# A change to a kernel

A Trainium2 kernel in raw Bass. Each change is traced through the code before it is run; then its result is given, and at the end why.

## The inputs

From the reference program:

~~~python
D_MODEL = 1024
BATCH = 1
SEQ = 1024
DEPTH = 2
DEC_BATCH = 8
DEC_SEQ = 16
PAST_LEN = 1024
CHUNK = 64
Q_BLOCK = 128
N_EVEN = (DEPTH + 1) // 2
N_ODD = DEPTH // 2
DN_ALPHA = (2.0 * DEPTH) ** 0.25
DN_BETA = (8.0 * DEPTH) ** -0.25
LN_EPS = 1e-5
NORM_EPS = 1e-6
ROPE_THETA = 500000.0
MLA_HEADS = 8
MLA_Q_LORA = 256
MLA_KV_LORA = 256
MLA_NOPE = 64
MLA_ROPE = 32
MLA_V = 64
MLA_SCALE = (MLA_NOPE + MLA_ROPE) ** -0.5
RET_HEADS = 8
RET_DK = 64
RET_DV = 64
RET_THETA = 10000.0
GLA_HEADS = 4
GLA_DK = 64
GLA_DV = 128
GLA_LOW_RANK = 16
GLA_GATE_NORM = 16.0
SWA_HEADS = 8
SWA_KV_HEADS = 2
SWA_GROUP = SWA_HEADS // SWA_KV_HEADS
SWA_HD = 64
WINDOW = 128
WINDOW_CHUNKS = WINDOW // CHUNK
SWA_ROT = SWA_HD // 4
SWA_SCALE = SWA_HD ** -0.5
D_FF = 2816
CONV_W = 3
EVEN_SIZES = (MLA_Q_LORA, MLA_KV_LORA, MLA_ROPE, RET_HEADS * RET_DK, RET_HEADS * RET_DK, RET_HEADS * RET_DV, RET_HEADS * RET_DV)
IN_EVEN = sum(EVEN_SIZES)
IN_ODD = sum(ODD_SIZES)
~~~

The reference program's inputs, by name, type and shape:

~~~text
x_prompt: float32 [1, 1024, 1024]
x_sample: float32 [8, 16, 1024]
cache_mla_ckv: float32 [1, 8, 1024, 256]
cache_mla_kpe: float32 [1, 8, 1024, 32]
state_ret: float32 [1, 8, 8, 64, 64]
state_gla: float32 [1, 8, 4, 64, 128]
cache_swa_k: float32 [1, 8, 128, 2, 64]
cache_swa_v: float32 [1, 8, 128, 2, 64]
state_ffn_conv: float32 [2, 8, 2, 5632]
w_in_even: float32 [1, 1024, 2592]
mla_q_norm: float32 [1, 256]
mla_w_uq: float32 [1, 256, 768]
mla_kv_norm: float32 [1, 256]
mla_w_ukv: float32 [1, 256, 1024]
ret_norm: float32 [1, 512]
w_out_even: float32 [1, 1024, 1024]
w_in_odd: float32 [1, 1024, 2320]
gla_w_a2: float32 [1, 16, 256]
gla_b_a: float32 [1, 256]
gla_norm: float32 [1, 512]
swa_sinks: float32 [1, 8]
w_out_odd: float32 [1, 1024, 1024]
ffn_w_up: float32 [2, 1024, 5632]
ffn_conv_w: float32 [2, 3, 5632]
ffn_conv_b: float32 [2, 5632]
ffn_w_down: float32 [2, 2816, 1024]
ln_mix_g: float32 [2, 1024]
ln_mix_b: float32 [2, 1024]
ln_ffn_g: float32 [2, 1024]
ln_ffn_b: float32 [2, 1024]
~~~

## The kernel

This version passes the check below. Parts that the changes do not touch are left out, as marked.

~~~python
from contextlib import contextmanager
import numpy as np
import concourse.bass as bass
from concourse import mybir
F = mybir.dt.float32
R = mybir.dt.float32r
ACT = mybir.ActivationFunctionType
ALU = mybir.AluOpType
AX = mybir.AxisListType
P = 128
D = 1024
KD = D // P
SEQ = 1024
TP = SEQ // P
NT = TP + 1
TOK = NT * P
NB = 8
ST = 16
# ... lines 19 to 21 left out
NORM_EPS = 1e-6
# ... lines 23 to 25 left out
HD = 64
FF = 2816
NJ = FF // P
GRP = 384
# ... lines 30 to 33 left out
        self.eng, self.sem, self.done, self.n, self.i, self.per = eng, sem, 0, 0, None, 0
# ... lines 35 to 39 left out
    def loop(self, count, per):
        self.done, self.n, self.per = self.done + self.n, 0, per
        with self.eng.Fori(0, count) as i:
            self.i = i
            yield i
        assert self.n == per, (str(self.sem), "links in a turn:", self.n)
        self.done, self.n, self.i = self.done + count * per, 0, None
class Ctx:
    def __init__(self, nc, A):
        self.nc, self.A = nc, A
    def sb(self, name, shape, dt=F):
        return self.nc.alloc_sbuf_tensor(name, shape, dt)
    def sem(self, name):
        return self.nc.alloc_semaphore(name=name)
def one(ap, i):
    return ap[bass.ds(i, 1)].squeeze(0)
class Split:
    def __init__(self, c, name, n, width, src, ring=4):
        self.c, self.n, self.width, self.src, self.ring = c, n, width, src, ring
        self.raw = c.sb(name + "_raw", [P, ring, width])
        self.hi = c.sb(name + "_hi", [P, n, width], R)
        self.lo = c.sb(name + "_lo", [P, n, width], R)
        self.ld = [c.sem(f"{name}_loaded{s}") for s in range(ring)]
        self.w_hi = c.sem(name + "_hi_done")
        self.w_split = [c.sem(f"{name}_split_{e}") for e in ("pool", "dve")]
    def load(self, sp, i=0):
        for k in range(self.n):
            sp.wait_ge(self.w_split[k % 2], i * (self.n // 2) + k // 2 + 1)
            sp.dma_start(self.raw[:, k % self.ring, :], self.src(i, k)).then_inc(self.ld[k % self.ring], 16)
    def make_hi(self, act, i=0, ks=None):
        for k in ks or range(self.n):
            act.wait_ge(self.ld[k % self.ring], i * (self.n // self.ring) * 16 + (k // self.ring + 1) * 16)
            self.c.nc.scalar.activation(self.hi[:, k, :], self.raw[:, k % self.ring, :], ACT.Copy).then_inc(self.w_hi, 1)
    def free_slots(self, pool):
        for split in self.w_split:
            pool.sem_inc(split, self.ring // 2)
    def make_lo(self, eng, ops, half, i=0):
        for k in range(half, self.n, 2):
            eng.wait_ge(self.w_hi, i * self.n + k + 1)
            ops.tensor_tensor(self.lo[:, k, :], self.raw[:, k % self.ring, :],
                              self.hi[:, k, :].bitcast(F), ALU.subtract).then_inc(self.w_split[half], 1)
    def wait(self, pe, k, i=0):
        pe.wait_ge(self.w_split[k % 2], i * (self.n // 2) + k // 2 + 1 + self.ring // 2)
def mm3(nc, out, a, b, first, last):
    nc.tensor.matmul(out, a[0], b[0], start=first, stop=False)
    nc.tensor.matmul(out, a[0], b[1], start=False, stop=False)
    return nc.tensor.matmul(out, a[1], b[0], start=False, stop=last)
def project_tile(c, pe, w, t, out, cols, i=0):
    for k in range(KD):
        if t == 0:
            w.wait(pe, k, i)
        xs = slice(t * P, (t + 1) * P)
        last = mm3(c.nc, out, (c.xTh[:, k, xs], c.xTl[:, k, xs]), (w.hi[:, k, cols], w.lo[:, k, cols]),
                   k == 0, k == KD - 1)
    return last
def phase_start(c):
    nc, A = c.nc, c.A
    ld, hi, ms = c.sem("start_loaded"), c.sem("start_hi"), c.sem("start_done")
    raw = c.XM
# ... lines 99 to 121 left out
    nc, A, PS = c.nc, c.A, c.PS
# ... lines 123 to 126 left out
    nrm = c.sb("lat_norm", [P, 512])
    tmp = c.sb("kpe_tmp", [P, GRP])
    prj, ev, tr, tev, kp = (c.sem("lat_" + s) for s in ("projected", "evacuated", "transposed", "latT_ready", "kpe_projected"))
    rs_in, rs_out, nd, ld, outs, dch, ach = (c.sem("lat_" + s) for s in
                                       ("squares", "rstd", "normed", "consts", "stored", "dve", "act"))
# ... lines 132 to 207 left out
    link(nc.vector.tensor_reduce(out=mx, in_=scores, axis=AX.X, op=ALU.max))
    return nc.vector.tensor_scalar(nm, mx, -scale, None, ALU.mult)
def phase_mla_prompt(c, M):
    nc, A, PS = c.nc, c.A, c.PS
# ... lines 212 to 224 left out
    (wvl, wla, wlb, vp, vr, prj, ca, cd, kcp, ap_, ar, sc, nms, ex, tr, ptd, pta, pv, ow, dch) = (c.sem("mla_" + s) for s in names)
# ... lines 226 to 235 left out
    with nc.Block() as block:
# ... lines 237 to 252 left out
        def _(pe):
# ... lines 254 to 261 left out
            with pe.Fori(0, MLA_H // 2) as r:
# ... lines 263 to 298 left out
                def transposes(u):
                    pe.wait_ge(ex, U * r + u + 1)
                    if u:
                        evacuated(u - 1)
                    for b in range(u % TP + 1):
                        last = nc.tensor.transpose(PS[:, 4 + b // 4, tok(b % 4)], Pb[:, u % 2, tok(b)], c.ident[:])
                    last.then_inc(tr, 1)
                def values(u):
                    x, i = u // TP, u % TP
                    pe.wait_ge(ow, U * r + u + 1)
                    for b in range(i + 1):
                        last = nc.tensor.matmul(PS[:, 6, 0:64], PTs[:, u % 2, b, :], V[:, b, bass.ds((2 * r + x) * 64, 64)],
                                                start=b == 0, stop=b == i)
                    last.then_inc(pv, 1)
# ... lines 313 to 375 left out
        def _(dve):
            link = Chain(dve, dch)
            nc.vector.tensor_copy(KTb[64:96, :], M.KT[64:96, 0:SEQ]).then_inc(kcp, 1)
            with link.loop(MLA_H // 2, 78) as r:
                def chunk(x, n):
                    g = CHUNKS[n]
                    dve.wait_ge(prj, 10 * r + 5 * x + n + 1)
                    xs = slice(g * GRP, (g + 1) * GRP)
# ... lines 384 to 415 left out
def phase_mla_sample(c, M):
    nc, A, PS = c.nc, c.A, c.PS
    NK = PAST // P + 1
# ... lines 419 to 430 left out
    (kl0, kl1, ol_, vl, qd, sc, nms, ex, tr, pt, pv, orr, otr, otd, uv, dch) = (c.sem("ms_" + s) for s in names)
    rcd = c.sem("ms_reciprocal")
    kl = (kl0, kl1)
    scored = PS[:, 0:3, :].rearrange("p b n -> p (b n)")[:, 0:NK * P]
# ... lines 435 to 447 left out
    with nc.Block() as block:
# ... lines 449 to 457 left out
        def _(sp):
            sp.dma_start(M.KT[96:97, 0:NB * P], A["mla_own"]).then_inc(ol_, 16)
            def load(b, s):
                sp.dma_start(ckvT[:, s], one(A["c_ckvT"], b)).then_inc(kl[s], 16)
                sp.dma_start(kpeT[s][64:96, 0:PAST], one(A["c_kpeT"], b)).then_inc(kl[s], 16)
# ... lines 463 to 509 left out
        def _(act):
            def step(b, s, now, last1, last2):
                if now:
                    act.wait_ge(nms, b + 1)
                    nc.scalar.activation(Pb[:, s, :], scored, ACT.Exp, bias=nm[:, s:s + 1], scale=MLA_SCALE, accum_out=rs[:, s:s + 1]).then_inc(ex, 1)
                if last1:
                    act.wait_ge(tr, b)
                    nc.scalar.activation(PTs[:, 1 - s, 4:NK, :], PS[:, 4:6, :].rearrange("p b n -> p (b n)")[:, 0:(NK - 4) * P]
                                         .rearrange("p (b n) -> p b n", n=P), ACT.Copy).then_inc(pt, 1)
# ... lines 519 to 526 left out
        def _(dve):
            def prepare(b, s):
# ... lines 529 to 531 left out
                nc.vector.tensor_copy(qpb[64:96, s, :].rearrange("p (h t) -> p h t", h=MLA_H),
                                      M.qpe[64:96, :, bass.ds(b * ST, ST)]).then_inc(qd, 1)
            def step(b, s, now, last1, last2):
                if now:
                    dve.wait_ge(sc, b + 1)
                    nc.vector.tensor_reduce(out=mx[:, s:s + 1], in_=scored, axis=AX.X, op=ALU.max).then_inc(dch, 1)
                    dve.wait_ge(dch, b + 1)
                    nc.vector.tensor_scalar(nm[:, s:s + 1], mx[:, s:s + 1], -MLA_SCALE, None, ALU.mult).then_inc(nms, 1)
                    if not isinstance(b, int) or b + 1 < NB:
                        prepare(b + 1, 1 - s)
                if last2:
                    dve.wait_ge(pv, b - 1)
                    dve.wait_ge(rcd, b - 1)
                    dve.wait_ge(otr, b - 1)
                    nc.vector.tensor_scalar(ol[:], PS[:, 6, 0:256], ri[:, s:s + 1], None, ALU.mult).then_inc(orr, 1)
                if last1:
                    dve.wait_ge(tr, b)
# ... lines 549 to 552 left out
            prepare(0, 0)
            slots(dve, step)
            dve.wait_ge(uv, 1)
            nc.vector.tensor_copy(c.XM[:, TP, 0:512], PS[:, 0, :])
def phase_linear(c, ret, G=None):
    nc, A, PS = c.nc, c.A, c.PS
    tag = "ret" if ret else "gla"
# ... lines 560 to 576 stand in the diff
    vm = c.sb(tag + "_vm", [P, NB, P])
    squares = c.sb(tag + "_squares", [P, NT * P])
    st = c.sb(tag + "_stat", [P, NT * HH])
    nrm = c.sb(tag + "_normw", [P, 512])
    if ret:
# ... lines 582 to 822 stand in the diff
    gaT = c.sb("gaT", [32, TOK])
    wa = c.sb("w_a2", [17, 256])
    g = c.sb("g_log", [P, NT, 256])
    a = c.sb("g_abs", [P, NT, 256])
    names = ("consts", "projected", "gaT_ready", "ones", "logits", "gates", "sums", "sum_read", "steps", "dve", "act", "x")
    (cl, prj, gr, on, lg, gt, su, srd, dn, dch, ach, _) = (c.sem("gate_" + s) for s in names)
    with nc.Block() as block:
        @block.sync
        def _(sp):
            sp.dma_start(wa[:], A["w_a2b"]).then_inc(cl, 16)
            w.load(sp)
            sp.wait_ge(cl, 16)
        @block.gpsimd
        def _(pool):
            w.free_slots(pool)
            w.make_lo(pool, nc.gpsimd, 0)
            nc.gpsimd.memset(gaT[:], 1.0).then_inc(on, 1)
        @block.tensor
        def _(pe):
            for q in range(3):
                xs = slice(q * GRP, (q + 1) * GRP)
                for k in range(KD):
                    w.wait(pe, k)
                    last = mm3(nc, PS[:, q, 0:GRP], (w.hi[:, k, :], w.lo[:, k, :]), (c.xTh[:, k, xs], c.xTl[:, k, xs]), k == 0, k == KD - 1)
                last.then_inc(prj, 1)
            pe.wait_ge(cl, 16)
# ... lines 849 to 867 left out
        def _(act):
            w.make_hi(act)
            act.wait_ge(on, 1)
            for q in range(3):
                act.wait_ge(prj, q + 1)
                nc.scalar.activation(gaT[0:16, q * GRP:(q + 1) * GRP], PS[0:16, q, 0:GRP], ACT.Copy).then_inc(gr, 1)
            act.wait_ge(lg, 1)
            af = a[:].rearrange("p t n -> p (t n)")
            nc.scalar.activation(af, lgp, ACT.Abs).then_inc(ach, 1)
            act.wait_ge(ach, 1)
            nc.scalar.activation(af, af, ACT.Exp, scale=-1.0).then_inc(ach, 1)
# ... lines 879 to 881 left out
            eB = G.eB[:].rearrange("p t n -> p (t n)")
            eN = G.eN[:].rearrange("p t n -> p (t n)")
# ... lines 884 to 902 left out
def phase_swa(c):
    nc, A, PS = c.nc, c.A, c.PS
    W = 384
    NK = NB + 1
    w = Split(c, "swaw", KD, 2 * W, lambda i, k: A["w_swa"][k])
    qk = c.sb("swa_qk", [P, 3, 320])
# ... lines 909 to 917 left out
    ta = c.sb("swa_ta", [P, 5, 16])
    tb = c.sb("swa_tb", [P, 5, 16])
# ... lines 920 to 923 left out
    (cl, chl, prj, qkr, vr, tr, qkT, sc, nms, ex, ptt, ptr, pta, pv, ow, outs, dch, cpy, ko) = (c.sem("swa_" + s) for s in names)
# ... lines 925 to 930 left out
    with nc.Block() as block:
# ... lines 932 to 954 left out
        def _(pe):
            with pe.Fori(0, 2) as i:
                def project(t):
                    xs = slice(t * P, (t + 1) * P)
                    for k in range(KD):
                        if t == 0:
                            w.wait(pe, k)
                        rhs = tuple(part[:, k, bass.ds(i * W, W)] for part in (w.hi, w.lo))
                        last = mm3(nc, PS[:, t % 2, 0:W], (c.xTh[:, k, xs], c.xTl[:, k, xs]), rhs, k == 0, k == KD - 1)
                    last.then_inc(prj, 1)
                def transposes(t):
                    pe.wait_ge(qkr, 9 * i + t + 1)
                    pe.wait_ge(qkT, 9 * i + t + 1)
                    for q in range(2):
                        nc.tensor.transpose(PS[:, 2, q * P:(q + 1) * P], qk[:, t % 3, q * P:(q + 1) * P], c.ident[:])
                    last = nc.tensor.transpose(PS[0:64, 3, 0:P], qk[:, t % 3, 256:320], c.ident[:])
                    last.then_inc(tr, 1)
                def scores(t):
                    pe.wait_ge(qkT, 9 * i + t + 2)
                    for h in range(4):
                        o = PS[:, 4 + h // 2, (h % 2) * 256:(h % 2) * 256 + 256]
                        keys = KT[0:HD + 4, max(t - 1, 0) * P:(t + 1) * P]
                        last = nc.tensor.matmul(o[:, 0:P] if t == 0 else o, QT[0:HD + 4, slot(t), h, :], keys, start=True, stop=True,
                                                skip_group_check=True)
                    last.then_inc(sc, 1)
# ... lines 980 to 989 left out
                def values(t):
                    nb = 1 if t == 0 else 2
                    pe.wait_ge(ptr, UN * i + t + 1)
                    pe.wait_ge(vr, 9 * i + t + 1)
                    for h in range(4):
                        for b in range(nb):
                            last = nc.tensor.matmul(PS[:, 6, h * 64:(h + 1) * 64], PTs[:, t % 2, h * nb + b, :], v[:, t - nb + 1 + b, :],
                                                    start=b == 0, stop=b == nb - 1, skip_group_check=True)
                    last.then_inc(pv, 1)
# ... lines 999 to 1171 left out
        self.ep, self.var, self.std, self.rs, self.nd, self.gd, self.xr = (c.sem(tag + s) for s in names)
# ... lines 1173 to 1206 left out
    nc, A, PS = c.nc, c.A, c.PS
# ... lines 1208 to 1215 left out
    (gl, xl, xu, mt, mh, ml, om, xt, xh, xlo, dch) = (c.sem(tag + s) for s in names)
# ... lines 1217 to 1328 left out
def phase_ffn(c, layer):
    nc, A, PS = c.nc, c.A, c.PS
# ... lines 1331 to 1347 left out
    (cl, la, lb, ld, uh, us, dh, dsp, um, ur, c0, cvd, hl, sk, si, gr, ghd, gs, dm, ad, outs, dch) = (c.sem(tag + s) for s in names)
# ... lines 1349 to 1362 left out
    with nc.Block() as block:
# ... lines 1364 to 1409 left out
        def _(pe):
            def up(j):
                for ab in range(2):
                    pe.wait_ge(us, 2 * j + ab + 1)
                    for q in range(3):
                        ge(pe, ur, 6 * j + 3 * ab + q - 2)
                        xs = slice(q * GRP, (q + 1) * GRP)
# ... lines 1417 to 1478 left out
        def _(dve):
# ... lines 1480 to 1486 left out
            def gate(j):
                dve.wait_ge(si, j + 1)
                dve.wait_ge(cvd, 2 * j + 2)
                ge(dve, gs, j)
                nc.vector.tensor_tensor(gf[:, 0:SEQ], cv[:, 0, 2:US], cv[:, 1, 2:US], ALU.mult)
                new_a, new_b = (cv[:, ab, US:].rearrange("p (b t) -> p b t", b=NB)[:, :, 2:] for ab in range(2))
                nc.vector.tensor_tensor(gf[:, SEQ:].rearrange("p (b t) -> p b t", b=NB), new_a, new_b, ALU.mult).then_inc(gr, 1)
            def add(j, t, par):
# ... lines 1495 to 1518 left out
def phase_ffn_norm(c, layer):
    nc, A, PS = c.nc, c.A, c.PS
# ... lines 1521 to 1524 left out
    (cl, xt, xh, xlo, dch, outs) = (c.sem(tag + s) for s in names)
    dst = A["x1"] if layer == 0 else A["o_y"]
# ... lines 1527 to 1582 left out
def build(nc, A, mask_columns, stages=99):
    c = Ctx(nc, A)
    c.at = mask_columns
    c.xTh = c.sb("xT_hi", [P, KD, TOK], R)
    c.xTl = c.sb("xT_lo", [P, KD, TOK], R)
    c.XM = c.sb("x_or_mix", [P, NT, D])
    c.ident = c.sb("ident", [P, P])
    c.PS = nc.alloc_psum_tensor("psum", [P, 8, 512], F)
# ... lines 1591 to 1618 left out
    if stages > 7:
        with nc.cleanup_on_exit():
            G = Bag()
# ... lines 1622 to 1637 left out
def constants():
    tok = np.arange(P)
# ... lines 1640 to 1643 left out
    tri = (tok[:, None] <= tok[None, :]).astype(np.float32)
# ... lines 1645 to 1654 left out
    for group, members in groups.items():
        rows = max(m[n].shape[0] for n in members)
        parts, at = [], 0
        for n in members:
            full = np.zeros((rows, m[n].shape[1]), np.float32)
            full[:m[n].shape[0]] = m[n]
            cols[n] = at
            at += full.shape[1]
            parts.append(full)
        out[group] = np.concatenate(parts, 1)
    qr = np.zeros((8, 3, 4, P))
    kr = np.zeros((8, NT, P))
    for e in range(2):
        for half in range(2):
            qr[2 * e + half, e] = tok // 64 == half
# ... lines 1670 to 1674 left out
    out["swa_c_rows"] = NEG * (np.arange(NB)[:, None] != np.repeat(np.arange(NB), P)[None, :])
    cos, sin = rope_angles(pos, ROPE, 500000.0)
    out["kpe_tab"] = np.concatenate([cos.T, cos.T, -sin.T, sin.T], 0)
    tiles = lambda a: np.ascontiguousarray(a.reshape(NT, P, -1).transpose(1, 0, 2))
    cos, sin = rope_angles(pos, HD, 10000.0)
    out["ret_cos"] = tiles(np.concatenate([cos, cos], 1))
    out["ret_sin"] = tiles(np.concatenate([-sin, sin], 1))
    cos, sin = rope_angles(pos, HD // 4, 500000.0)
# ... lines 1683 to 1698 stand in the diff
    out = {}
    xs = np.concatenate([f["x_prompt"].reshape(SEQ, D), f["x_sample"].reshape(P, D)])
    out["x_in"] = xs.reshape(NT, P, D)
    out["xT"] = xs.T.reshape(KD, P, TOK).transpose(1, 0, 2).reshape(P, KD * TOK)
    we = f["w_in_even"][0]
    kpe = we[:, 512:544]
    sw = np.concatenate([kpe[:, 16:], kpe[:, :16]], 1)
    out["w_lat"] = np.concatenate([we[:, :512], kpe, sw, kpe, sw], 1).reshape(KD, P, 640)
    parts = [we[:, 544 + 512 * n:544 + 512 * (n + 1)].reshape(D, 4, P) for n in range(4)]
    out["w_ret"] = np.stack(parts, 2).transpose(1, 0, 2, 3).reshape(4, KD, P, 512)
# ... lines 1709 to 1720 left out
    out["state_ret"] = f["state_ret"][0]
# ... lines 1722 to 1758 left out
def returned(o):
# ... lines 1760 to 1763 left out
    kv = []
# ... lines 1765 to 1769 left out
    kp, ks, vp, vs = kv
# ... lines 1771 to 1775 left out
def kernel(**inputs):
# ... lines 1777 to 1781 left out
    A = {n[3:]: nc.dram_tensor(n, a.shape, mybir.dt.from_np(a.dtype), kind="ExternalInput").ap() for n, a in arrays.items()}
    for n, shape in OUTPUTS.items():
        A[n] = nc.dram_tensor(n, shape, F, kind="ExternalOutput").ap()
    A["x1"] = nc.dram_tensor("x_between_layers", (NT, P, D), F, kind="Internal").ap()
# ... lines 1786 to 1788 left out
~~~

## The check

Each version is built for the chip and then run in the instruction-level simulator with its race detector on. The run must end, and the outputs must be finite and agree with the reference within bounds. A version can fail by a data race, a semaphore race, a deadlock, NaN or inf, wrong values, a read of memory that it has not written, or a refusal by the build. The simulator fills memory that was never written with NaN and refuses most reads of bytes that still belong to an earlier tile.

## Change 1, to the kernel above

~~~diff
--- before.py
+++ after.py
@@ -560,17 +560,17 @@
     DK = P if ret else 64
     HH = 2 if ret else 1
     W = 2 * DK + 2 * P
-    w = Split(c, tag + "w", KD, W, lambda i, k: one(A["w_" + tag], i)[k] if not isinstance(i, int) else A["w_" + tag][i, k])
+    w = Split(c, tag + "w", KD, W, lambda i, k: A["w_" + tag][i, k])
     qk = c.sb(tag + "_qk", [P, 3, 2 * DK])
     vz = c.sb(tag + "_v", [P, 4, HH * P])
-    def values(t):
-        return vz[:, t % 4, :].rearrange("p (b d) -> p b d", d=64)[:, 0::3, :] if ret else vz[:, t % 4, :]
-    sg = c.sb(tag + "_gate", [P, NT, P])
+    base = 512 if ret else 0
+    def values(n):
+        return vz[:, n % 4, :].rearrange("p (b d) -> p b d", d=64)[:, 0::3, :] if ret else vz[:, n % 4, :]
+    sg = c.sb(tag + "_gate", [P, 2, NT, P])
     QK = c.sb(tag + "_qkT", [DK, 3, 2, P])
     PT = c.sb(tag + "_pT", [P, 2, HH, P])
     S = c.sb(tag + "_state", [DK, 3, P])
     tS = c.sb(tag + "_kv", [DK, P])
-    os_ = c.sb(tag + "_o", [P, NT, P])
     S0 = c.sb(tag + "_s0", [DK, NB, P])
     SN = c.sb(tag + "_s1", [DK, NB, P])
     Qm = c.sb(tag + "_qTm", [DK, NB, P])
@@ -582,241 +582,306 @@
         rC = c.sb("ret_cos", [P, NT, HD])
         rS = c.sb("ret_sin", [P, NT, HD])
         rp = c.sb("ret_pow", [P, 2, 4 * 4])
-        rG = c.sb("ret_decay", [P, 4, 2, P])
+        rG = c.sb("ret_decay", [P, 4, 2])
+        blk = c.sb("ret_blocks", [P, P])
         ta = c.sb("ret_ta", [P, 4, HD])
         tb = c.sb("ret_tb", [P, 4, HD])
     else:
         Sc = c.sb("gla_sc", [DK, 2, P])
-    names = ("consts", "projected", "qk_ready", "vg_ready", "transposed", "qkT_ready", "scored", "pT_ready", "kv_done", "state_ready",
-             "pv_done", "o_ready", "stats", "rstd", "turn_done", "vm_ready", "s0_loaded", "stored", "s1_ready", "dve", "act", "qm_zero", "s0_free", "sc_ready")
-    (cl, prj, qkr, vgr, tr, qkT, sc, ptr, kv, sr, pv, orr, sti, sto, td, vmr, s0l, outs, s1r, dch, ach, qz, s0f, scr) = (c.sem(f"{tag}_{s}") for s in names)
+    names = ("consts", "projected", "chunk_used", "qk_ready", "vg_ready", "transposed", "qkT_ready", "scored", "pT_ready", "kv_done", "state_ready",
+             "pv_done", "o_ready", "stats", "rstd", "turn_done", "vm_ready", "s0_loaded", "stored", "s1_ready", "dve", "act", "zeroed", "s0_used", "sc_ready")
+    (cl, prj, cu, qkr, vgr, tr, qkT, sc, ptr, kv, sr, pv, orr, sti, sto, td, vmr, s0l, outs, s1r, dch, ach, qz, s0u, scr) = (c.sem(f"{tag}_{s}") for s in names)
     TURNS = 4
+    TILES = TURNS * NT
     N_OUT = 4 if ret else 2
     tri = c.masks[:, c.at["TRI"]:c.at["TRI"] + P]
     tris = c.masks[:, c.at["TRIS"]:c.at["TRIS"] + P]
     with nc.Block() as block:
         @block.sync
         def _(sp):
+            w.load(sp, 0)
             sp.dma_start(nrm[:], A[tag + "_norm"].partition_broadcast(P)).then_inc(cl, 16)
             if ret:
                 sp.dma_start(rC[:], A["ret_cos"]).then_inc(cl, 16)
                 sp.dma_start(rS[:], A["ret_sin"]).then_inc(cl, 16)
                 sp.dma_start(rp[:], A["ret_pow"]).then_inc(cl, 16)
                 sp.dma_start(rG[:], A["ret_decay"]).then_inc(cl, 16)
-            with sp.Fori(0, TURNS) as i:
-                w.load(sp, i)
-            sp.wait_ge(outs, 16 * N_OUT * TURNS + 1)
+                sp.dma_start(blk[:], A["ret_blocks"]).then_inc(cl, 16)
+            sp.wait_ge(qz, 1)
+            for i in range(TURNS):
+                if i:
+                    sp.wait_ge(s0u, i)
+                if ret:
+                    for h in range(2):
+                        sp.dma_start(S0[64 * h:64 * h + 64, :, 64 * h:64 * h + 64],
+                                     A["state_ret"][:, 2 * i + h].rearrange("b k v -> k b v")).then_inc(s0l, 16)
+                else:
+                    sp.dma_start(S0[:], A["state_gla"][:, i].rearrange("b k v -> k b v")).then_inc(s0l, 16)
+                if i + 1 < TURNS:
+                    w.load(sp, i + 1)
+                sp.wait_ge(sr, 9 * i + 9)
+                if ret:
+                    for h in range(2):
+                        sp.dma_start(A["o_ret_p"][2 * i + h], S[64 * h:64 * h + 64, TP % 3, 64 * h:64 * h + 64]).then_inc(outs, 16)
+                else:
+                    sp.dma_start(A["o_gla_p"][i], S[:, TP % 3, :]).then_inc(outs, 16)
+                sp.wait_ge(s1r, i + 1)
+                if ret:
+                    for h in range(2):
+                        sp.dma_start(A["o_ret_s"][:, 2 * i + h].rearrange("b k v -> k b v"),
+                                     SN[64 * h:64 * h + 64, :, 64 * h:64 * h + 64]).then_inc(outs, 16)
+                else:
+                    sp.dma_start(A["o_gla_s"][:, i].rearrange("b k v -> k b v"), SN[:]).then_inc(outs, 16)
+            sp.wait_ge(outs, 16 * N_OUT * TURNS)
         @block.gpsimd
         def _(pool):
-            for started in (prj, td, s0f, qkT, ptr, orr, outs):
-                pool.sem_inc(started, 1)
+            w.free_slots(pool)
             nc.gpsimd.memset(S0[:], 0.0)
             nc.gpsimd.memset(vz[:], 0.0)
             nc.gpsimd.memset(Qm[:], 0.0).then_inc(qz, 1)
-            w.free_slots(pool)
-            with pool.Fori(0, TURNS) as i:
-                w.make_lo(pool, nc.gpsimd, 0, i)
+            w.make_lo(pool, nc.gpsimd, 0, 0)
+            for i in range(TURNS):
+                if i + 1 < TURNS:
+                    w.make_lo(pool, nc.gpsimd, 0, i + 1)
                 pool.wait_ge(vgr, 9 * i + 9)
                 for b in range(NB):
                     dst = vm[:, b, :].rearrange("p (h d) -> p h d", h=2) if ret else vm[:, b, :]
                     own = c.masks[:, c.at["OWN8"] + b:c.at["OWN8"] + b + 1]
                     own = own.unsqueeze(2).broadcast_to([P, 2, 64]) if ret else own.broadcast_to([P, P])
-                    last = nc.gpsimd.tensor_tensor(dst, values(TP), own, ALU.mult)
+                    last = nc.gpsimd.tensor_tensor(dst, values(9 * i + TP), own, ALU.mult)
                 last.then_inc(vmr, 1)
         @block.tensor
         def _(pe):
-            with pe.Fori(0, TURNS) as i:
-                def transposes(t):
-                    pe.wait_ge(qkr, 9 * i + t + 1)
-                    pe.wait_ge(qkT, 9 * i + t + 1)
-                    for q in range(HH):
-                        last = nc.tensor.transpose(PS[:, 2, q * P:(q + 1) * P], qk[:, t % 3, q * P:(q + 1) * P], c.ident[:])
-                    last.then_inc(tr, 1)
-                def scores(t):
-                    pe.wait_ge(qkT, 9 * i + t + 2)
-                    pe.wait_ge(ptr, 9 * i + t + 1)
-                    for h in range(HH):
-                        r = slice(64 * h, 64 * h + 64)
-                        last = nc.tensor.matmul(PS[:, 3 + h, 0:P], QK[r, t % 3, 1, :], QK[r, t % 3, 0, :], start=True, stop=True)
-                    last.then_inc(sc, 1)
-                    pe.wait_ge(vgr, 9 * i + t + 1)
-                    kt = qk[:, t % 3, DK:2 * DK]
-                    if t < TP:
-                        pe.wait_ge(sr, 9 * i + t + 1 if t else 9 * i + 1)
-                        nc.tensor.matmul(PS[0:DK, 6, 0:P], kt, values(t), start=True, stop=True).then_inc(kv, 1)
+            def project(n):
+                i, t = n // NT, n % NT
+                xs = slice(t * P, (t + 1) * P)
+                if n >= 2:
+                    pe.wait_ge(qkr, n - 1)
+                    pe.wait_ge(vgr, n - 1)
+                for k in range(KD):
+                    if t == 0:
+                        w.wait(pe, k, i)
+                    last = mm3(nc, PS[:, n % 2, 0:W], (c.xTh[:, k, xs], c.xTl[:, k, xs]), (w.hi[:, k, :], w.lo[:, k, :]),
+                               k == 0, k == KD - 1)
+                    if t == TP and k < KD - 1:
+                        last.then_inc(cu, 1)
+                last.then_inc(prj, 1)
+            def transposes(n):
+                pe.wait_ge(qkr, n + 1)
+                if n:
+                    pe.wait_ge(qkT, n)
+                for q in range(HH):
+                    last = nc.tensor.transpose(PS[:, 2, q * P:(q + 1) * P], qk[:, n % 3, q * P:(q + 1) * P], c.ident[:])
+                last.then_inc(tr, 1)
+            def scores(n):
+                i, t = n // NT, n % NT
+                pe.wait_ge(qkT, n + 1)
+                if n:
+                    pe.wait_ge(ptr, n)
+                for h in range(HH):
+                    r = slice(64 * h, 64 * h + 64)
+                    last = nc.tensor.matmul(PS[:, 3 + h, 0:P], QK[r, n % 3, 1, :], QK[r, n % 3, 0, :], start=True, stop=True)
+                last.then_inc(sc, 1)
+                pe.wait_ge(vgr, n + 1)
+                kt = qk[:, n % 3, DK:2 * DK]
+                if t < TP:
+                    pe.wait_ge(sr, n + 1)
+                    nc.tensor.matmul(PS[0:DK, 6, 0:P], kt, values(n), start=True, stop=True).then_inc(kv, 1)
+                else:
+                    pe.wait_ge(vmr, i + 1)
+                    pe.wait_ge(sr, n + 1)
+                    for g in range(2):
+                        last = nc.tensor.matmul(PS[0:DK, 6 + g, :], kt, vm[:, 4 * g:4 * g + 4, :].rearrange("p b v -> p (b v)"),
+                                                start=True, stop=True)
+                    last.then_inc(kv, 1)
+            def outputs(n):
+                i, t = n // NT, n % NT
+                pe.wait_ge(ptr, n + 1)
+                if n:
+                    pe.wait_ge(orr, n)
+                if t < TP:
+                    if ret:
+                        nc.tensor.matmul(PS[:, 5, 0:P], QK[:, n % 3, 0, :], S[:, n % 3, :], start=True, stop=False)
                     else:
-                        pe.wait_ge(vmr, i + 1)
-                        pe.wait_ge(sr, 9 * i + 9)
-                        for g in range(2):
-                            last = nc.tensor.matmul(PS[0:DK, 6 + g, :], kt, vm[:, 4 * g:4 * g + 4, :].rearrange("p b v -> p (b v)"),
-                                                    start=True, stop=True)
-                        last.then_inc(kv, 1)
-                def outputs(t):
-                    pe.wait_ge(ptr, 9 * i + t + 2)
-                    pe.wait_ge(orr, 9 * i + t + 1)
-                    if t < TP:
-                        if ret:
-                            nc.tensor.matmul(PS[:, 5, 0:P], QK[:, t % 3, 0, :], S[:, t % 3, :], start=True, stop=False)
-                        else:
-                            pe.wait_ge(scr, 8 * i + t + 1)
-                            nc.tensor.matmul(PS[:, 5, 0:P], QK[:, t % 3, 0, :], Sc[:, t % 2, :], start=True, stop=False)
-                    else:
-                        pe.wait_ge(s0l, 16 * HH * (i + 1))
-                        for b in range(NB):
-                            nc.tensor.matmul(PS[:, 5, 0:P], Qm[:, b, :], S0[:, b, :], start=b == 0, stop=False)
-                    for h in range(HH):
-                        last = nc.tensor.matmul(PS[:, 5, 0:P], PT[:, t % 2, h, :], vz[:, t % 4, h * P:(h + 1) * P],
-                                                start=False, stop=h == HH - 1)
-                    last.then_inc(pv, 1)
-                for s in range(NT + 3):
-                    if s < NT:
-                        if s >= 2:
-                            pe.wait_ge(qkr, 9 * i + s - 1)
-                            pe.wait_ge(vgr, 9 * i + s - 1)
-                        project_tile(c, pe, w, s, PS[:, s % 2, 0:W], slice(0, W), i).then_inc(prj, 1)
-                    if 0 <= s - 1 < NT:
-                        transposes(s - 1)
-                    if 0 <= s - 2 < NT:
-                        scores(s - 2)
-                    if 0 <= s - 3 < NT:
-                        outputs(s - 3)
+                        pe.wait_ge(scr, TP * i + t + 1)
+                        nc.tensor.matmul(PS[:, 5, 0:P], QK[:, n % 3, 0, :], Sc[:, n % 2, :], start=True, stop=False)
+                else:
+                    pe.wait_ge(s0l, 16 * HH * (i + 1))
+                    for b in range(NB):
+                        nc.tensor.matmul(PS[:, 5, 0:P], Qm[:, b, :], S0[:, b, :], start=b == 0, stop=False)
+                for h in range(HH):
+                    last = nc.tensor.matmul(PS[:, 5, 0:P], PT[:, n % 2, h, :], vz[:, n % 4, h * P:(h + 1) * P],
+                                            start=False, stop=h == HH - 1)
+                last.then_inc(pv, 1)
+            pe.wait_ge(qz, 1)
+            for s in range(TILES + 3):
+                if s < TILES:
+                    project(s)
+                if 0 <= s - 1 < TILES:
+                    transposes(s - 1)
+                if 0 <= s - 2 < TILES:
+                    scores(s - 2)
+                if 0 <= s - 3 < TILES:
+                    outputs(s - 3)
         @block.scalar
         def _(act):
-            act.wait_ge(qz, 1)
-            with act.Fori(0, TURNS) as i:
-                act.wait_ge(prj, 9 * i + 1)
-                w.make_hi(act, i)
-                act.wait_ge(s0f, i + 1)
-                if ret:
-                    for h in range(2):
-                        act.dma_start(S0[64 * h:64 * h + 64, :, 64 * h:64 * h + 64],
-                                      A["state_ret"][:, bass.ds(2 * i + h, 1)].squeeze(1).rearrange("b k v -> k b v")).then_inc(s0l, 16)
-                else:
-                    act.dma_start(S0[:], A["state_gla"][:, bass.ds(i, 1)].squeeze(1).rearrange("b k v -> k b v")).then_inc(s0l, 16)
-                act.wait_ge(td, i + 1)
-                for s in range(NT + 3):
-                    if s < NT:
-                        act.wait_ge(prj, 9 * i + s + 2)
-                        src = PS[:, s % 2, 2 * DK:2 * DK + P]
-                        nc.scalar.activation(values(s), src.rearrange("p (h d) -> p h d", h=2) if ret else src, ACT.Copy)
-                        nc.scalar.activation(sg[:, s, :], PS[:, s % 2, 2 * DK + P:W], ACT.Silu).then_inc(vgr, 1)
-                    if 0 <= s - 1 < NT:
-                        t = s - 1
-                        act.wait_ge(tr, 9 * i + t + 1)
-                        if t == TP:
-                            nc.scalar.activation(Qm[:].rearrange("p b (c t) -> p (b c) t", t=ST)[:, 0::NB + 1, :],
-                                                 PS[0:DK, 2, 0:P].rearrange("p (b t) -> p b t", t=ST), ACT.Copy)
-                        if ret:
-                            nc.scalar.activation(QK[:, t % 3], PS[:, 2, 0:2 * P].rearrange("p (q n) -> p q n", q=2), ACT.Copy).then_inc(qkT, 1)
+            def make_hi(i, ks):
+                for k in ks:
+                    if i:
+                        if k < KD - 1:
+                            act.wait_ge(cu, (KD - 1) * (i - 1) + k + 1)
                         else:
-                            nc.scalar.activation(QK[:, t % 3, 0, :], PS[0:64, 2, 0:P], ACT.Copy)
-                            nc.scalar.activation(QK[:, t % 3, 1, :], PS[64:128, 2, 0:P], ACT.Copy).then_inc(qkT, 1)
-                    if 0 <= s - 3 < NT:
-                        t = s - 3
-                        act.wait_ge(pv, 9 * i + t + 1)
-                        nc.scalar.activation(os_[:, t, :], PS[:, 5, 0:P], ACT.Copy).then_inc(orr, 1)
+                            act.wait_ge(prj, 9 * i)
+                    w.make_hi(act, i, (k,))
+            def finish_stats(i):
                 act.wait_ge(sti, i + 1)
                 nc.scalar.activation(st[:], st[:], ACT.Ln).then_inc(ach, 1)
                 act.wait_ge(ach, i + 1)
                 nc.scalar.activation(st[:], st[:], ACT.Exp, scale=-0.5).then_inc(sto, 1)
-                act.wait_ge(sr, 9 * i + 9)
-                if ret:
-                    for h in range(2):
-                        act.dma_start(one(A["o_ret_p"], 2 * i + h), S[64 * h:64 * h + 64, TP % 3, 64 * h:64 * h + 64]).then_inc(outs, 16)
-                else:
-                    act.dma_start(one(A["o_gla_p"], i), S[:, TP % 3, :]).then_inc(outs, 16)
-                act.wait_ge(s1r, i + 1)
-                if ret:
-                    for h in range(2):
-                        act.dma_start(A["o_ret_s"][:, bass.ds(2 * i + h, 1)].squeeze(1).rearrange("b k v -> k b v"),
-                                      SN[64 * h:64 * h + 64, :, 64 * h:64 * h + 64]).then_inc(outs, 16)
-                else:
-                    act.dma_start(A["o_gla_s"][:, bass.ds(i, 1)].squeeze(1).rearrange("b k v -> k b v"), SN[:]).then_inc(outs, 16)
+            act.wait_ge(qz, 1)
+            make_hi(0, range(KD))
+            for s in range(TILES + 3):
+                nxt = s // NT + 1
+                roll = s % NT == TP and nxt < TURNS
+                if roll:
+                    make_hi(nxt, range(4))
+                if s < TILES:
+                    n, i, t = s, s // NT, s % NT
+                    act.wait_ge(prj, n + 1)
+                    if t == 0 and i >= 2:
+                        act.wait_ge(td, i - 1)
+                    src = PS[:, n % 2, 2 * DK:2 * DK + P]
+                    nc.scalar.activation(values(n), src.rearrange("p (h d) -> p h d", h=2) if ret else src, ACT.Copy)
+                    nc.scalar.activation(sg[:, i % 2, t, :], PS[:, n % 2, 2 * DK + P:W], ACT.Silu).then_inc(vgr, 1)
+                if 0 <= s - 1 < TILES:
+                    n, t = s - 1, (s - 1) % NT
+                    act.wait_ge(tr, n + 1)
+                    if t == TP:
+                        nc.scalar.activation(Qm[:].rearrange("p b (c t) -> p (b c) t", t=ST)[:, 0::NB + 1, :],
+                                             PS[0:DK, 2, 0:P].rearrange("p (b t) -> p b t", t=ST), ACT.Copy)
+                    if ret:
+                        nc.scalar.activation(QK[:, n % 3], PS[:, 2, 0:2 * P].rearrange("p (q n) -> p q n", q=2), ACT.Copy).then_inc(qkT, 1)
+                    else:
+                        nc.scalar.activation(QK[:, n % 3, 0, :], PS[0:64, 2, 0:P], ACT.Copy)
+                        nc.scalar.activation(QK[:, n % 3, 1, :], PS[64:128, 2, 0:P], ACT.Copy).then_inc(qkT, 1)
+                if roll:
+                    make_hi(nxt, range(4, KD))
+                if 0 <= s - 3 < TILES:
+                    n, i, t = s - 3, (s - 3) // NT, (s - 3) % NT
+                    act.wait_ge(pv, n + 1)
+                    nc.scalar.activation(c.XM[:, t, base + P * i:base + P * (i + 1)], PS[:, 5, 0:P], ACT.Copy).then_inc(orr, 1)
+                if s >= NT + 4 and (s - 4) % NT == 0:
+                    finish_stats((s - 4) // NT - 1)
+            finish_stats(TURNS - 1)
         @block.vector
         def _(dve):
             link = Chain(dve, dch)
-            dve.wait_ge(cl, 80 if ret else 16)
-            with link.loop(TURNS, 55 if ret else 42) as i:
-                w.make_lo(dve, nc.vector, 1, i)
-                hs = lambda ap: ap.unsqueeze(1).broadcast_to([P, 4, ap.shape[-1]])
-                def rotate(t):
-                    dve.wait_ge(vgr, 9 * i + t + 1)
+            hs = lambda ap: ap.unsqueeze(1).broadcast_to([P, 4, ap.shape[-1]])
+            def make_lo(i, ks):
+                for k in ks:
+                    dve.wait_ge(w.w_hi, i * KD + k + 1)
+                    nc.vector.tensor_tensor(w.lo[:, k, :], w.raw[:, k % w.ring, :], w.hi[:, k, :].bitcast(F),
+                                            ALU.subtract).then_inc(w.w_split[1], 1)
+            def rotate(n):
+                i, t = n // NT, n % NT
+                dve.wait_ge(prj, n + 1)
+                if ret:
+                    src = PS[:, n % 2, 0:256].rearrange("p (h d) -> p h d", h=4)
+                    nc.vector.tensor_tensor(ta[:], src, hs(rC[:, t, :]), ALU.mult)
+                    nc.vector.tensor_tensor(tb[:, :, 0:32], src[:, :, 32:64], hs(rS[:, t, 0:32]), ALU.mult)
+                    link(nc.vector.tensor_tensor(tb[:, :, 32:64], src[:, :, 0:32], hs(rS[:, t, 32:64]), ALU.mult))
+                    link(nc.vector.tensor_tensor(ta[:], ta[:], tb[:], ALU.add))
+                    pw = rp[:, t // TP, 4 * i:4 * i + 4].unsqueeze(2).broadcast_to([P, 4, HD])
+                    link(nc.vector.tensor_tensor(qk[:, n % 3, :].rearrange("p (h d) -> p h d", h=4), ta[:], pw, ALU.mult))
+                    dve.sem_inc(qkr, 1)
+                else:
+                    nc.vector.scalar_tensor_tensor(qk[:, n % 3, 0:64], PS[:, n % 2, 0:64], 64 ** -0.5,
+                                                   G.eB[:, t, 64 * i:64 * i + 64], ALU.mult, ALU.mult)
+                    nc.vector.tensor_tensor(qk[:, n % 3, 64:128], PS[:, n % 2, 64:128], G.eN[:, t, 64 * i:64 * i + 64],
+                                            ALU.mult).then_inc(qkr, 1)
+            def mask_and_state(n):
+                i, t = n // NT, n % NT
+                dve.wait_ge(sc, n + 1)
+                m = (tris if t == TP else tri).unsqueeze(1).broadcast_to([P, HH, P])
+                nc.vector.tensor_tensor(PT[:, n % 2], PS[:, 3:3 + HH, 0:P], m, ALU.mult).then_inc(ptr, 1)
+                if t < TP:
+                    if not ret:
+                        d = i * 24 + 3 * t
+                        nc.vector.tensor_scalar(Sc[:, n % 2, :], S[:, n % 3, :], G.dec[:, d:d + 1], None, ALU.mult).then_inc(scr, 1)
+                    dve.wait_ge(kv, n + 1)
+                    if t == 1 and i:
+                        dve.wait_ge(outs, 16 * N_OUT * (i - 1) + 16 * HH)
                     if ret:
-                        src = PS[:, t % 2, 0:256].rearrange("p (h d) -> p h d", h=4)
-                        nc.vector.tensor_tensor(ta[:], src, hs(rC[:, t, :]), ALU.mult)
-                        nc.vector.tensor_tensor(tb[:, :, 0:32], src[:, :, 32:64], hs(rS[:, t, 0:32]), ALU.mult)
-                        link(nc.vector.tensor_tensor(tb[:, :, 32:64], src[:, :, 0:32], hs(rS[:, t, 32:64]), ALU.mult))
-                        link(nc.vector.tensor_tensor(ta[:], ta[:], tb[:], ALU.add))
-                        pw = rp[:, t // TP, bass.ds(4 * i, 4)].unsqueeze(2).broadcast_to([P, 4, HD])
-                        link(nc.vector.tensor_tensor(qk[:, t % 3, :].rearrange("p (h d) -> p h d", h=4), ta[:], pw, ALU.mult))
-                        dve.sem_inc(qkr, 1)
+                        link(nc.vector.tensor_tensor(tS[:], PS[:, 6, 0:P], S[:, n % 3, :], ALU.add))
+                        link(nc.vector.scalar_tensor_tensor(S[:, (n + 1) % 3, :], tS[:], rG[:, i, 0:1], blk[:], ALU.mult, ALU.mult))
                     else:
-                        nc.vector.scalar_tensor_tensor(qk[:, t % 3, 0:64], PS[:, t % 2, 0:64], 64 ** -0.5,
-                                                       G.eB[:, t, bass.ds(64 * i, 64)], ALU.mult, ALU.mult)
-                        link(nc.vector.tensor_tensor(qk[:, t % 3, 64:128], PS[:, t % 2, 64:128],
-                                                G.eN[:, t, bass.ds(64 * i, 64)], ALU.mult))
-                        dve.sem_inc(qkr, 1)
-                def scale_state(t):
-                    link(nc.vector.tensor_scalar(Sc[:, t % 2, :], S[:, t % 3, :], G.dec[:, bass.ds(i * 24 + 3 * t, 1)], None, ALU.mult))
-                    dve.sem_inc(scr, 1)
-                def mask_and_state(t):
-                    dve.wait_ge(sc, 9 * i + t + 1)
-                    m = (tris if t == TP else tri).unsqueeze(1).broadcast_to([P, HH, P])
-                    nc.vector.tensor_tensor(PT[:, t % 2], PS[:, 3:3 + HH, 0:P], m, ALU.mult).then_inc(ptr, 1)
-                    if t < TP:
-                        if not ret:
-                            scale_state(t)
-                        dve.wait_ge(kv, 9 * i + t + 1)
-                        if ret:
-                            link(nc.vector.tensor_tensor(tS[:], PS[:, 6, 0:P], S[:, t % 3, :], ALU.add))
-                            link(nc.vector.tensor_tensor(S[:, (t + 1) % 3, :], tS[:], rG[:, bass.ds(i, 1), 0, :].squeeze(1), ALU.mult))
-                        else:
-                            link(nc.vector.tensor_scalar(tS[:], PS[0:DK, 6, 0:P], G.dec[:, bass.ds(i * 24 + 3 * t + 1, 1)], None, ALU.mult))
-                            link(nc.vector.scalar_tensor_tensor(S[:, (t + 1) % 3, :], S[:, t % 3, :], G.dec[:, bass.ds(i * 24 + 3 * t + 2, 1)],
-                                                                tS[:], ALU.mult, ALU.add))
+                        link(nc.vector.tensor_scalar(tS[:], PS[0:DK, 6, 0:P], G.dec[:, d + 1:d + 2], None, ALU.mult))
+                        link(nc.vector.scalar_tensor_tensor(S[:, (n + 1) % 3, :], S[:, n % 3, :], G.dec[:, d + 2:d + 3],
+                                                            tS[:], ALU.mult, ALU.add))
+                    dve.sem_inc(sr, 1)
+                else:
+                    dve.wait_ge(kv, n + 1)
+                    dve.wait_ge(s0l, 16 * HH * (i + 1))
+                    if i:
+                        dve.wait_ge(outs, 16 * N_OUT * i)
+                    link(nc.vector.tensor_tensor(SN[:].rearrange("p b v -> p (b v)"), PS[0:DK, 6:8, :].rearrange("p b n -> p (b n)"),
+                                                 S0[:].rearrange("p b v -> p (b v)"), ALU.add))
+                    if i + 1 < TURNS:
+                        link(nc.vector.memset(S[:, 0, :], 0.0))
                         dve.sem_inc(sr, 1)
+                    if ret:
+                        full, g = SN[:].rearrange("p b v -> p (b v)"), rG[:, i, 1:2]
+                        nc.vector.tensor_scalar(full, full, g, None, ALU.mult).then_inc(s1r, 1)
                     else:
-                        dve.wait_ge(kv, 9 * i + 9)
-                        dve.wait_ge(s0l, 16 * HH * (i + 1))
-                        dve.wait_ge(outs, 16 * N_OUT * i + 1)
-                        link(nc.vector.tensor_tensor(SN[:].rearrange("p b v -> p (b v)"), PS[0:DK, 6:8, :].rearrange("p b n -> p (b n)"),
-                                                     S0[:].rearrange("p b v -> p (b v)"), ALU.add))
-                        if ret:
-                            g = rG[:, bass.ds(i, 1), 1, :].broadcast_to([P, NB, P])
-                        else:
-                            g = G.decs[:, bass.ds(NB * i, NB)].unsqueeze(2).broadcast_to([DK, NB, P])
-                        link(nc.vector.tensor_tensor(SN[:], SN[:], g, ALU.mult))
-                        dve.sem_inc(s1r, 1)
-                        dve.wait_ge(pv, 9 * i + 9)
-                        dve.sem_inc(s0f, 1)
-                dve.wait_ge(outs, 16 * N_OUT * i + 1)
-                link(nc.vector.memset(S[:, 0, :], 0.0))
-                dve.sem_inc(sr, 1)
-                for s in range(NT + 2):
-                    if s < NT:
-                        rotate(s)
-                    if s >= 2:
-                        mask_and_state(s - 2)
-                dve.wait_ge(orr, 9 * i + 9 + 1)
-                o = os_[:].rearrange("p t (h d) -> p (t h) d", h=HH)
-                dv = P // HH
-                stb = st[:].unsqueeze(2).broadcast_to([P, NT * HH, dv])
+                        g = G.decs[:, NB * i:NB * i + NB].unsqueeze(2).broadcast_to([DK, NB, P])
+                        nc.vector.tensor_tensor(SN[:], SN[:], g, ALU.mult).then_inc(s1r, 1)
+            dv = P // HH
+            stb = st[:].rearrange("p (t h) -> p t h", h=HH).unsqueeze(3).broadcast_to([P, NT, HH, dv])
+            big = squares[:].rearrange("p (t h d) -> p t h d", h=HH, d=dv)
+            def turn_out(i):
+                return c.XM[:, :, base + P * i:base + P * (i + 1)]
+            def centre(i):
+                dve.wait_ge(orr, 9 * i + 9)
+                dve.wait_ge(pv, 9 * i + 9)
+                dve.sem_inc(s0u, 1)
+                o = turn_out(i).rearrange("p t (h d) -> p t h d", h=HH)
                 if ret:
                     link(nc.vector.tensor_reduce(out=st[:], in_=o, axis=AX.X, op=ALU.add))
                     link(nc.vector.tensor_scalar(st[:], st[:], -1.0 / dv, None, ALU.mult))
                     link(nc.vector.tensor_tensor(o, o, stb, ALU.add))
-                big = squares[:].rearrange("p (h d) -> p h d", d=dv)
+            def spread(i):
+                o = turn_out(i).rearrange("p t (h d) -> p t h d", h=HH)
                 link(nc.vector.tensor_tensor(big, o, o, ALU.mult))
                 link(nc.vector.tensor_reduce(out=st[:], in_=big, axis=AX.X, op=ALU.add))
-                link(nc.vector.tensor_scalar(st[:], st[:], 1.0 / dv, NORM_EPS, ALU.mult, ALU.add))
-                dve.sem_inc(sti, 1)
+                nc.vector.tensor_scalar(st[:], st[:], 1.0 / dv, NORM_EPS, ALU.mult, ALU.add).then_inc(sti, 1)
+            def gate(i):
                 dve.wait_ge(sto, i + 1)
-                link(nc.vector.tensor_tensor(o, o, stb, ALU.mult))
-                nw = nrm[:, bass.ds(P * i, P)].unsqueeze(1).broadcast_to([P, NT, P])
-                link(nc.vector.tensor_tensor(os_[:], os_[:], nw, ALU.mult))
-                base = 512 if ret else 0
-                link(nc.vector.tensor_tensor(c.XM[:, :, bass.ds(P * i + base, P)], os_[:], sg[:], ALU.mult))
-                dve.sem_inc(td, 1)
+                o = turn_out(i)
+                oh = o.rearrange("p t (h d) -> p t h d", h=HH)
+                nw = nrm[:, P * i:P * (i + 1)].unsqueeze(1).broadcast_to([P, NT, P])
+                link(nc.vector.tensor_tensor(oh, oh, stb, ALU.mult))
+                link(nc.vector.tensor_tensor(o, o, nw, ALU.mult))
+                nc.vector.tensor_tensor(o, o, sg[:, i % 2], ALU.mult).then_inc(td, 1)
+            nc.vector.memset(S[:, 0, :], 0.0).then_inc(sr, 1)
+            make_lo(0, range(1, KD, 2))
+            dve.wait_ge(cl, 96 if ret else 16)
+            for s in range(TILES + 2):
+                nxt = s // NT + 1
+                roll = s % NT == TP and nxt < TURNS
+                if roll:
+                    make_lo(nxt, (1, 3))
+                if s < TILES:
+                    rotate(s)
+                if s >= 2:
+                    mask_and_state(s - 2)
+                if roll:
+                    make_lo(nxt, (5, 7))
+                if s >= NT + 3:
+                    i, p = (s - 3) // NT - 1, (s - 3) % NT
+                    if p < 3:
+                        (centre, spread, gate)[p](i)
+            for part in (centre, spread, gate):
+                part(TURNS - 1)
 def phase_gates(c, G):
     nc, A, PS = c.nc, c.A, c.PS
     w = Split(c, "wga", KD, P, lambda i, k: A["w_ga"][k])
@@ -1683,16 +1748,17 @@
     out["swa_tab"] = tiles(np.concatenate([cos, cos, -sin, sin], 1))
     gamma = np.log(1.0 - 2.0 ** (-5.0 - np.arange(8)))
     pw = np.zeros((P, 2, 4, 4))
-    gd = np.zeros((P, 4, 2, P))
+    gd = np.zeros((P, 4, 2))
     for kind, (local, length) in enumerate(((tok, P), (tok % ST, ST))):
         for pair in range(4):
             for h in range(2):
                 g = gamma[2 * pair + h]
                 pw[:, kind, pair, h] = np.exp(g * (local + 1))
                 pw[:, kind, pair, 2 + h] = np.exp(-g * (local + 1)) * HD ** -0.5
-                gd[64 * h:64 * h + 64, pair, kind, 64 * h:64 * h + 64] = np.exp(g * length)
+                gd[64 * h:64 * h + 64, pair, kind] = np.exp(g * length)
     out["ret_pow"] = pw.reshape(P, 2, 16)
     out["ret_decay"] = gd
+    out["ret_blocks"] = (tok[:, None] // 64 == tok[None, :] // 64)
     return {n: np.ascontiguousarray(a, dtype=np.float32) for n, a in out.items()}, cols
 def layout(x):
     f = {n: np.asarray(a) for n, a in x.items()}
~~~

### Trace

1. The hunks in order.
 - Declarations: `sg` becomes [P,2,NT,P], `os_` goes, `rG` shrinks to [P,4,2], `blk` is new, and `cu` and `s0u` replace other names.
 - SP takes over the weight, S0 and output DMAs, with waits on `qz`, `s0u`, `sr`, `s1r` and `outs`.
 - Pool drops the starting increments and unrolls its turns.
 - PE runs 36 tiles as one pipeline over banks 0-7.
 - ACT interleaves `make_hi` with the tiles and writes outputs straight into `c.XM`.
 - DVE interleaves `make_lo`, state and statistics, and its `outs` waits move.
 - Constants: `ret_decay` changes shape and `ret_blocks` is added.

2. Space and new constants. For ret, `sg` grows by 4608 bytes a partition and `os_` frees 4608. `rG` falls from 4096 bytes to 32 and `blk` adds 512, so the phase shrinks. `blk` and `rG` are loaded on `cl`; six DMAs give 96, and DVE waits `96 if ret else 16`. `rG[:, i, 0:1]` is a [P,1] scalar and `blk` an SBUF tensor. The product `tS * gamma * blk` equals the old block-diagonal decay. This closes.

3. Does the weight ring deadlock now that turns overlap? `free_slots` gives each `w_split` 2. For turn 1, load k=4 needs `w_split[0]` >= 7, that is 2 + 4 + one turn-1 lo on Pool. Load k=7 needs `w_split[1]` >= 8, that is DVE's lo for k=1 and 3. DVE makes those at s=8 before `rotate(8)`. They need hi k=0..3, which ACT makes at the top of s=8 after `cu` >= 4. `project(8)` supplies `cu` after waiting only `qkr` >= 7 and `vgr` >= 7, both given at s=6. Hi k=7 waits `prj` >= 9, given by the same tile. DVE reaches (5,7) after `mask_and_state(6)`, which needs only PE's `scores(6)`. No cycle exists. Each hi/lo overwrite follows `cu` or `prj` for its chunk, so the last matmul read is ordered too.

4. PSUM banks. `project(n)` waits `qkr` and `vgr` >= n-1, so bank n%2 has been drained of tile n-2. Bank 2 waits `qkT` >= n, banks 3-4 wait `ptr` >= n, and bank 5 waits `orr` >= n. Bank 6 waits `sr` >= n+1. At n=9, sr is 1+8=9 before tile 8, and the memset adds the tenth after the linked SN add has read banks 6-7. The count 10 matches.

5. Rings in SBUF. `qk` slot n%3 is rewritten after `prj` >= n+1; PE issued `scores(n-3)` earlier, and the Trainium skill's TensorE page says matmuls start and complete in program order. `QK` slot n%3 follows `tr` of transposes(n), behind outputs(n-3). `vz` slot n%4 follows ACT's own `pv` wait for n-4. `Sc` and `PT` follow `sc` >= n+1, behind outputs(n-2). `sg[:, i % 2]` at i=2 waits `td` >= 1, the gate of turn 0. All are ordered.

6. Is S0 safe, and is `s0l` met fully? Turn i loads wait `s0u` >= i. DVE increments it in `centre` after `pv` >= 9i+9 and after its own SN add. The previous turn's consumers have already waited the full `16 * HH` count, so `s0l` never mixes turns. This closes.

7. The statistics pipeline: centre, spread and gate of turn 0 run at DVE s=12, 13, 14. `orr` >= 9 comes at ACT s=11. ACT's `finish_stats(0)` is at s=13 and waits `sti`, given at DVE s=13; DVE's gate at s=14 waits `sto`. The last turn is finished after both loops. No circular wait appears. `tensor_reduce(out=st[:], in_=o)` pairs [P,18] with [P,9,2] after reduction; the element counts match, and whether the builder objects to the ranks is not shown.

8. The moved `outs` waits. The old DVE code waited `16 * N_OUT * i + 1` before each turn's memset, before any of that turn's stores could be issued, so that count needed every earlier store. The new SP issues, per turn, HH stores of S after `sr`, then HH stores of SN after `s1r`. All go to the one semaphore `outs`, with no wait on `outs` until the very end.

9. First trip for ret, turn 1, t=1 (n=10): `dve.wait_ge(outs, 16 * N_OUT * (i - 1) + 16 * HH)` is 32. It is meant to say that the two `o_ret_p` stores of turn 0 have read `S[:, 2]`, which the next lines rewrite, since (10+1)%3 = 2. What can be in flight? SP issues the p stores once `sr` reaches 9, after `mask_and_state(7)`. It issues the two `o_ret_s` stores once `s1r` reaches 1, in `mask_and_state(8)`. DVE reaches the wait in `mask_and_state(10)`, later than both. So four stores, 64 increments, can be outstanding against a wait for 32.

10. Does issue order on SP close it? The Trainium skill's DMA page says completion is not FIFO per issuing engine, and that two DMAs in flight sharing a semaphore can satisfy a wait before the first has landed. Thus 32 can be reached partly by `o_ret_s` increments while an `o_ret_p` store still reads S slot 2. Nothing else orders DVE with those p stores: `s1r` goes from DVE to SP, and `s0u` likewise. The wait can be met by different increments.

11. A middle trip, turn 1, t=TP: `dve.wait_ge(outs, 16 * N_OUT * i)` is 64, for all turn-0 stores before SN is rewritten. SP may already have issued turn 1's p stores, since `sr` >= 18 came after t=7 in the previous DVE slot. Those add up to 32 further increments. Turns 2 and 3 repeat both shapes at 96/128 and 160/192. For gla the counts are 16 and 32, with one p and one s store each. The final SP wait is for the whole total and is sound.

12. Weighing. The ring, bank and state counts close, and no deadlock was found. The rank difference in the reduce is an open but minor risk. The partial count on `outs` is ambiguous at the first turn boundary of whichever linear phase runs first, on every schedule as far as ordering goes; the data hazard on S slot 2 follows from it. The forecast is that the race detector reports the semaphore `outs` at one of those waits, ahead of any visible wrong value.

Verdict before the run: it fails with a semaphore race (chance of passing: 30 in 100).

### Result

The version failed with a data race.

~~~text
PsumBankConflict: PSUM bank conflict (core 0): Activation READ(psum) and the earlier DVE READ(psum) both use PSUM bank 0, partitions 0-31, and nothing orders them: the earlier instruction is DVE instruction #523 and engine Activation is only synchronized with DVE instructions through #521.
Prior Instruction I-4813 : DVE TensorTensor out=[dt.float32@ret_tb_set:[[256, 128], [64, 4], [1, 32]]] in=[dt.float32@psum_set+32:[[4096, 128], [64, 4], [1, 32]], dt.float32@ret_sin_set:[[576, 128], [0, 4], [1, 32]]] op=AluOpType.mult 
Current Instruction I-4454 : ACT Activation wait:S[ret_projected]>=1 out=[dt.float32@ret_v_set:[[1024, 128], [192, 2], [1, 64]]] in=[dt.float32@psum_set+256:[[4096, 128], [1, 128]], 0, 1, 0] func=ActivationFunctionType.Copy 
~~~

## Trying a fix

For `ret`, tile 0, Activation #I-4454 reads columns 256-383 of PSUM bank 0 for `values(n)` after `ret_projected` >= 1. DVE #523 reads the same bank in `rotate`, writing `tb`. The change made `rotate` wait `prj` instead of `vgr`, so `project(n)` releases both engines; step 4 ordered only PE against them. Different columns still share bank and quadrants. `rotate` must follow both ACT reads: `vgr` >= n+1 supplies that and implies `prj`. Banks 2 and 5 have only ACT as reader, banks 3, 4, 6 and 7 only DVE.

Steps 9 and 10 stand as a second fault: stores uncounted by the DVE waits at t=1 share `outs`. SP waiting after each group of stores orders later increments behind counted ones, without another semaphore.

~~~diff
--- before.py
+++ after.py
@@ -627,4 +627,5 @@
                     sp.dma_start(A["o_gla_p"][i], S[:, TP % 3, :]).then_inc(outs, 16)
                 sp.wait_ge(s1r, i + 1)
+                sp.wait_ge(outs, 16 * N_OUT * i + 16 * HH)
                 if ret:
                     for h in range(2):
@@ -633,5 +634,5 @@
                 else:
                     sp.dma_start(A["o_gla_s"][:, i].rearrange("b k v -> k b v"), SN[:]).then_inc(outs, 16)
-            sp.wait_ge(outs, 16 * N_OUT * TURNS)
+                sp.wait_ge(outs, 16 * N_OUT * (i + 1))
         @block.gpsimd
         def _(pool):
@@ -785,5 +786,5 @@
             def rotate(n):
                 i, t = n // NT, n % NT
-                dve.wait_ge(prj, n + 1)
+                dve.wait_ge(vgr, n + 1)
                 if ret:
                     src = PS[:, n % 2, 0:256].rearrange("p (h d) -> p h d", h=4)
~~~

ACT gives `vgr` for tile n without needing `rotate(n)`, and at s=8 its first four hi chunks need only `cu` and loads already allowed, so no cycle appears. SP's new counts are 32 and 64 per turn for `ret`, 16 and 32 for `gla`, matching the DVE waits; SP waits there only for its own stores. A further fault in the later turns or in `gla`, hidden by the early stop, is the main risk. Passing is likelier than not. Chance of passing: 76 in 100.

The patched version passed the check.

The patched version passed, though no chip ran it. It cures the bank conflict: `rotate` now follows ACT's reads, giving up its start beside them. No run tested the `outs` lines alone or reported an `outs` race. They order each store group behind the last, but give up overlap: the `o_ret_s` or `o_gla_s` stores wait for the turn's first group, and the next turn's S0 load waits for both.

## Why change 1 failed

The Trainium skill's PSUM page decides the case: two engines may not use one bank and quadrant at once, reads against reads included. It reports `PSUM_COLLISION` and mostly wrong read data for a ScalarE read with a VectorE read, so a chip could meet both where the two reads overlap in time (not run). Before the change, `dve.wait_ge(vgr, 9 * i + t + 1)` held DVE back until ACT's Silu, its last read of the tile, had completed.

The trace in hindsight. Step 4 went wrong. It closed the banks with "`project(n)` waits `qkr` and `vgr` >= n-1, so bank n%2 has been drained of tile n-2". That orders PE's writes against the readers but never tests the two readers of tile n against each other. Step 1 also omitted the moved wait in `rotate`, which the diff prints as a removed `vgr` line and an added `prj` line. It also has `cu` replace another name and SP take over the weight loads, though `cu` is an added semaphore and SP already made those loads; neither slip bears on the failure.

Comparing the `prj` waits on ACT and DVE for n = 0, with the PSUM page's rule, would have shown it.

Step 12's statement that the bank counts close repeats step 4's error. Its forecast that `outs` is reported first failed: the conflict arises at tile 0, while the `outs` waits on DVE begin in turn 1. The arithmetic in steps 9 to 11 recounts correctly (wait 32 with up to 64 issued, wait 64 with up to 96). The wait for 32 is a real second fault by the code: the uncounted increments were ordered neither after that wait nor after the increments that it counted. No run reported it, and in the patched version SP's waits put them after the counted ones.

To carry over. When a wait is moved from another engine's completion to the shared producer, list every engine that reads or writes the same bank and quadrant of PSUM and check that something orders the accesses of every two different engines, reads against reads and disjoint columns included.
